# A change to a kernel

A Trainium2 kernel in raw Bass. Each change is traced through the code before it is run; then its result is given, and at the end why.

## The inputs

From the reference program:

~~~python
D_MODEL = 1024
BATCH = 1
SEQ = 512
DEPTH = 1
D_G = D_MODEL // 4
N_GROUPS = 5
D_MIX = N_GROUPS * D_G
N_SUB = 4
HEAD_DIM = D_G // N_SUB
CONV_A = 3
CONV_D = 31
CHUNK = 128
POOL_WINDOWS = (2, 4, 8, 16)
MEM_LEN = 256
LN_EPS = 1e-5
DEEPNORM_ALPHA = (2.0 * DEPTH) ** 0.25
DEEPNORM_BETA = (8.0 * DEPTH) ** -0.25
SPLIT_SIZES = (D_G, D_G, D_G, D_G, D_G, D_G, D_G, D_G, D_G, D_MIX)
D_IN = sum(SPLIT_SIZES)
SPLIT_OFFSETS = tuple(int(o) for o in np.cumsum(SPLIT_SIZES)[:-1])
DEPTH_2 = 2
N_MIXERS = 2
N_MLSTM = (DEPTH_2 + 1) // 2
N_HGRN = DEPTH_2 // 2
CHUNK_2 = 64
M_HEADS = 8
M_DV = D_MODEL // M_HEADS
M_DQK = M_DV // 2
M_QK = M_HEADS * M_DQK
M_V = M_HEADS * M_DV
M_PROJ = 2 * M_QK + 2 * M_V + 2 * M_HEADS
CONV_K = 4
IGATE_CAP = 15.0
HG_EXPAND = 128
HG_HEADS = D_MODEL // HG_EXPAND
HG_DK = HG_EXPAND
HG_DV = D_MODEL // HG_HEADS
HG_PROJ = 2 * HG_HEADS * HG_DK + 2 * D_MODEL
D_FF = 2816
N_EXPERTS = 8
TOP_K = 2
D_FF_EXPERT = D_FF // 2
EPS = 1e-6
NEG = -1e30
def setup_inputs(seed=0):
    out = dict(first_inputs(seed))
    for name, value in second_inputs(seed + 1).items():
        if name != "x":
            out[name + "_2"] = value
    return out
def setup_inputs(seed=0):
    import zlib
    import numpy as np
    out = dict(_drawn_inputs(seed))
    spreads = {}
    factors = {'mem': 3.363,
     'sg_ln_g': 8.0,
     'sg_ln_b': 8.0,
     'sg_b': 4.582,
     'pool_scale': 3.612,
     'cc_dw_b': 8.0,
     'cc_ln_g': 6.406,
     'cc_ln_b': 6.761,
     'w_kv': 3.581,
     'norm1_w_2': 5.624,
     'norm2_w_2': 3.582,
     'final_norm_w_2': 8.894,
     'm_i_bias_2': 8.0,
     'm_conv_b_2': 55.938,
     'm_norm_w_2': 8.0,
     'h_norm_w_2': 8.0}
    for name, (base, spread) in spreads.items():
        noise = np.random.default_rng([zlib.crc32(name.encode()), seed]).standard_normal(out[name].shape)
        drawn = base * np.exp(spread * noise) if base else spread * noise
        out[name] = __import__('jax').numpy.asarray(drawn.astype(out[name].dtype))
    for name, factor in factors.items():
        out[name] = (out[name] * factor).astype(out[name].dtype)
    return out
~~~

## The kernel

This version passes the check below. Parts that the changes do not touch are left out, as marked.

~~~python
import itertools
from contextlib import ExitStack
import concourse.bass as bass
from concourse import mybir
F32 = mybir.dt.float32
U32 = mybir.dt.uint32
ALU = mybir.AluOpType
ACT = mybir.ActivationFunctionType
AX = mybir.AxisListType.X
P = 128
S = 512
ST = S // P
D = 1024
KD = D // P
# ... lines 15 to 21 left out
KE = FFE // P
EXPERTS = 8
# ... lines 24 to 31 left out
CAPS = (CAP, 192, 160, 160, 144, 128, 128, 128)
FIRST = tuple(sum(CAPS[:r]) for r in range(EXPERTS))
# ... lines 34 to 44 left out
def columns(table):
    at, out = 0, {}
# ... lines 47 to 52 left out
class Link:
    def __init__(self, sem):
        self.sem, self.n = sem, 0
    def on(self, eng):
        def step(ins):
            self.n += 1
            ins.then_inc(self.sem, 1)
            eng.wait_ge(self.sem, self.n)
            return ins
        return step
class Stream:
    def __init__(self):
        self.uses, self.last, self.done = [0] * SLOTS, [0] * SLOTS, 0
    def place(self, n, kt, dram, order=None, base=0):
        plan = Plan()
        plan.order = order or list(range(n))
        plan.n, plan.kt, plan.dram, plan.base = n, kt, dram, base
        plan.done = self.done
        plan.uses = list(self.uses)
        plan.free = list(self.last)
# ... lines 73 to 83 left out
def rows(i, n):
    return slice(i * n, (i + 1) * n)
class Chip:
    def __init__(self, nc, ctx):
# ... lines 88 to 90 left out
        self.HN = sb("x_norm", [P, KD, S])
# ... lines 92 to 114 left out
        self.small = sb("small", [P, 64])
# ... lines 116 to 127 left out
        self.ps = ctx.enter_context(nc.psum_tensor("banks", [P, 8, S], F32))
        self.loaded = [self.sem(f"slot{s}_loaded") for s in range(SLOTS)]
        self.blocks_done = self.sem("blocks_done")
        self.evac = self.sem("blocks_out")
        self.vlink, self.alink, self.glink = (Link(self.sem(n)) for n in ("dve_step", "act_step", "pool_step"))
# ... lines 133 to 144 left out
    def sb(self, name, shape, dt=F32):
        return self.ctx.enter_context(self.nc.sbuf_tensor("sb_" + name, shape, dt))
    def sem(self, name):
        return self.ctx.enter_context(self.nc.semaphore(name))
# ... lines 149 to 154 left out
def load_first(m, sp, plan, last=SLOTS, first=0):
    w = plan.kt * P
    for b in range(first, min(last, plan.n)):
        s = plan.slot(b)
        if plan.free[s]:
            sp.wait_ge(m.blocks_done, plan.free[s])
        sp.dma_start(m.ring[:, s, 0:w], plan.dram[plan.order[b]]).then_inc(m.loaded[s], 16)
def load_rest(m, sp, plan):
    w = plan.kt * P
    def load(b, s):
        sp.wait_ge(m.blocks_done, b + (plan.done + 1 - SLOTS))
        sp.dma_start(m.ring[:, s, 0:w], plan.dram[b]).then_inc(m.loaded[s], 16)
    if plan.order != list(range(plan.n)):
        for b in range(SLOTS, plan.n):
            sp.wait_ge(m.blocks_done, b + (plan.done + 1 - SLOTS))
# ... lines 170 to 179 left out
def product(m, pe, plan, block, loop=True, after=None, first=None):
    def one(b, s, use, block=block):
        pe.wait_ge(m.loaded[s], use * 16 + 16 * (plan.uses[s] + 1))
        out = b + (plan.done + 1 - BANKS)
        if not isinstance(out, int) or out > 0:
            pe.wait_ge(m.evac, out)
        block(m.ps[:, s % BANKS, :], m.ring[:, s, :]).then_inc(m.blocks_done, 1)
    turns = plan.n // SLOTS if loop else 0
    if turns and first:
        one(0, 0, 0, first)
        for b in range(1, SLOTS):
            one(b, b, 0)
    if turns > bool(first):
        with pe.Fori(int(bool(first)), turns) as i:
            for s in range(SLOTS):
                one(i * SLOTS + s, s, i)
    for b in range(turns * SLOTS, plan.n):
        one(b, b % SLOTS, b // SLOTS)
        if after:
            after(b)
def by_features(m, act, kt, ready=None):
    def block(bank, w):
        for k in range(kt):
            if ready:
                ready(k)
            last = m.nc.tensor.matmul(bank[:, 0:act.shape[2]], w[:, rows(k, P)], act[:, k, :],
                                      start=(k == 0), stop=(k == kt - 1))
        return last
    return block
# ... lines 209 to 224 left out
        last = m.nc.tensor.matmul(out, lhs(k), rhs(k), start=(k == 0 and not onto), stop=(k == n - 1),
                                  skip_group_check=onto)
# ... lines 227 to 246 left out
class Pairs:
    def __init__(self, m, plan, first, n, act, sums, banks, by_pool, tokens=(), sets=None):
        self.m, self.plan, self.first, self.n, self.act, self.sums, self.banks = m, plan, first, n, act, sums, banks
        self.by_pool, self.tokens, self.next = by_pool, tokens, 0
        self.past = dict(m.past)
        self.kept = 6 if by_pool else 4
        for name, count in (("products", 6 * n), ("partials", self.kept * n), ("combined", 4 * n), ("inputs", 4),
                            ("added", 3 * n)):
            m.past[name] += count
        tile = lambda q, i: m.ring[:, rows(q, HK), D + i * P:D + (i + 1) * P]
        self.sets = sets or (lambda j: (tile(0, 0), (tile(1, 0), tile(1, 1), tile(0, 1))))
        part = lambda q, i: m.ring[:, 4 * q + 2 * i:4 * q + 2 * i + 2, D + 2 * P:D + 3 * P]
        self.of_1, self.of_7, self.of_16 = part(0, 0), part(0, 1), part(1, 0)
        if by_pool:
            self.OF_1, self.OF_7, self.OF_16, self.OF_2, self.OF_165, self.OF_74 = range(1, 7)
        else:
            self.OF_1, self.OF_7, self.OF_16, self.OF_165 = range(1, 5)
# ... lines 264 to 292 left out
    def product(self, pe, j, i):
        m = self.m
        b11, b12, b21, b22 = self.weights(j)
        t1, t2, t4 = self.differences(j)
        s1, s2, s3, s4 = self.sums
        r1, r2, r3 = self.banks(j)
        of = lambda first, half: lambda k: self.act[:, first + k, half]
        tile = lambda w: lambda k: w[:, k, :]
        go = multiply_tokens if j in self.tokens else multiply
        if i + 1 == P1:
            self.wait_loaded(pe, j)
            if j == 0:
                pe.wait_ge(m.evac, self.plan.done + self.first - 1)
            else:
                self.wait_read(pe, j - 1, C11)
            go(m, r1, HK, tile(b11), of(0, LO)).then_inc(m.products, 1)
        elif i + 1 == P7:
            pe.wait_ge(m.combined, self.weights_no(j, T3))
            if j == 0:
                pe.wait_ge(m.inputs, self.past["inputs"] + S3)
                pe.wait_ge(m.evac, self.plan.done + self.first)
            else:
                self.wait_read(pe, j - 1, C21)
            go(m, r2, HK, tile(b12), tile(s3)).then_inc(m.products, 1)
        elif i + 1 == P6:
            pe.wait_ge(m.combined, self.weights_no(j, T2))
            if j == 0:
                pe.wait_ge(m.inputs, self.past["inputs"] + S2)
            pe.wait_ge(m.partials, self.partial_no(j, self.OF_1))
            go(m, r1, HK, tile(t2), tile(s2), onto=True).then_inc(m.products, 1)
        elif i + 1 == P2:
            if j:
                pe.wait_ge(m.evac, self.blocks_no(j - 1))
            go(m, r3, HK, tile(b21), of(HK, LO)).then_inc(m.products, 1)
        elif i + 1 == P5:
            pe.wait_ge(m.partials, self.partial_no(j, self.OF_16))
            go(m, r1, HK, tile(t1), tile(s1), onto=True).then_inc(m.products, 1)
        elif i + 1 == P4:
            pe.wait_ge(m.combined, self.weights_no(j, T4))
            go(m, r2, HK, tile(t4), of(HK, HI), onto=True).then_inc(m.products, 1)
        else:
            if j == 0:
                pe.wait_ge(m.inputs, self.past["inputs"] + S4)
            pe.wait_ge(m.partials, self.partial_no(j, self.OF_165))
            go(m, r1, HK, tile(b22), tile(s4), onto=True).then_inc(m.blocks_done, 2)
# ... lines 338 to 360 left out
    def keep(self, act, j, which, to):
# ... lines 362 to 364 left out
        copy = lambda out, bank: m.nc.scalar.activation(out, self.halves(bank), ACT.Copy).then_inc(m.partials, 1)
# ... lines 366 to 414 left out
class Norm:
    def __init__(self, m, v, ones, sq, std, eps, centred, waits=True, bank=4):
        m.norms += 1
        m.means += centred
        m.waited += waits
        self.k, self.mean_k, self.in_k = m.norms, centred and m.means, waits and m.waited
        self.v, self.ones, self.sq, self.std, self.eps, self.bank = v, ones, sq, std, eps, bank
        self.n = v.shape[1]
# ... lines 423 to 429 left out
        bank, nt = m.ps[:, self.bank, :], self.n
# ... lines 431 to 436 left out
        bank = m.ps[:, self.bank + 1, :]
# ... lines 438 to 449 left out
    def root(self, m, act, load=True):
# ... lines 451 to 454 left out
        m.nc.scalar.activation(self.std, self.std, ACT.Exp, scale=-0.5).then_inc(m.norm_std, 1)
# ... lines 456 to 467 left out
class TokenNorm:
    def __init__(self, m, layer, half, spread=True, sums=True):
        m.rms += sums
        m.rms_spreads += spread
        self.i, self.base, self.sums = m.rms, (m.rms - 1) * KD, (m.rms - 1) * (KD - 1)
        self.spread_n, self.scaled = m.rms_spreads, (m.rms_spreads - 1) * KD
        self.scale, self.shift = scale_of(m, layer, half), shift_of(m, layer, half)
        self.scale_at = layer * 48 + half * 24 + 8
        self.sq = m.W[:, 8:10, :]
        self.acc = m.W[:, 10, :]
        self.std, self.inv = m.small[:, 40:40 + ST], m.small[:, 44:44 + ST]
        self.bank = 6
    def square(self, m, act, k, x, bias=0.0):
        if k >= 2:
            act.wait_ge(m.rms_sum, self.sums + k - 1)
        m.nc.scalar.activation(self.acc if k == 0 else self.sq[:, k % 2, :], x, ACT.Square,
                               bias=bias).then_inc(m.rms_sq, 1)
# ... lines 485 to 501 left out
    def root(self, m, act):
        act.wait_ge(m.rms_stat, self.i)
        m.nc.scalar.activation(self.std, m.ps[:, self.bank, 0:ST], ACT.Sqrt, bias=m.c("eps6")).then_inc(m.rms_std, 1)
# ... lines 505 to 518 left out
    def shift_tiles(self, m, act):
        for k in range(KD):
            act.wait_ge(m.rms_half, self.scaled + k + 1)
            m.nc.scalar.activation(m.HN[:, k, :], m.HN[:, k, :], ACT.Identity,
                                   bias=self.shift(k)).then_inc(m.hn_ready, 1)
    def need(self, m, pe):
        return lambda k: pe.wait_ge(m.hn_ready, self.scaled + k + 1)
def give(eng, ins, sem, count, by=1):
    ins.then_inc(sem, by)
    eng.wait_ge(sem, count)
DA, DGT, XC, XA, BA, CA, V, U, Q, GATE = 0, 2, 4, 6, 8, 10, 12, 14, 16, 18
# ... lines 530 to 532 left out
IN_BLOCKS = [DA, DA + 1, DGT, DGT + 1, Q, Q + 1, V, V + 1, U, U + 1, XC, XC + 1, XA, XA + 1, BA, BA + 1, CA,
# ... lines 534 to 543 left out
def finish_conditioning(m, step, first, last, sums, scales):
    nc = m.nc
    step(nc.vector.tensor_tensor(m.mod[:, 8 * first:8 * last], sums, m.p("ada_b")[:, 8 * first:8 * last], ALU.add))
    for layer, half, w in scales:
        to = layer * 48 + half * 24 + 8
# ... lines 549 to 552 left out
        last = m.nc.tensor.matmul(m.ps[:, bank, c * 8 + j:c * 8 + j + 1], sums[:, rows(j, P)], m.ones[:, 0:1],
                                  start=True, stop=True)
    return last
def stage_first(m, a):
    nc, A, W, ps = m.nc, m.A, m.W, m.ps
# ... lines 558 to 565 left out
    h_in, v, u = A[:, DA:DA + 2, :], A[:, V:V + 2, :], A[:, U:U + 2, :]
# ... lines 567 to 571 left out
    at = {name: b for b, name in enumerate(IN_BLOCKS)}
# ... lines 573 to 577 left out
    pairs = Pairs(m, inn, 0, len(names), m.X, [halves(m.HN[:, 2 * i:2 * i + 2, :]) for i in range(4)],
                  lambda j: tuple(ps[:, bank, 0:HALF] for bank in ((0, 1, 7), (7, 1, 0))[j % 2]), True)
    early = pairs.sets
    pairs.sets = lambda j: early(j) if j < last_pairs else (late_sets(j)[0], late_sets(j)[1:])
# ... lines 582 to 590 left out
    gated = m.sem("first_gated")
# ... lines 592 to 598 left out
    with nc.Block() as block:
        @block.sync
        def _(sp):
# ... lines 602 to 607 left out
            for to, source in ((m.cst[:], a["cst"]), (m.gw[:], a["gw"]), (m.sgw[:], a["sgw"]),
# ... lines 609 to 611 left out
                sp.dma_start(to, source).then_inc(m.s_small, 16)
# ... lines 613 to 616 left out
            def load(b):
                sp.wait_ge(m.blocks_done, inn.done + b + 1 - SLOTS)
# ... lines 619 to 630 left out
            sp.wait_ge(m.blocks_done, kv.done + kv.n)
# ... lines 632 to 639 left out
            sp.wait_ge(m.blocks_done, inn.done + 2 * last_pairs)
# ... lines 641 to 673 left out
        def _(pe):
# ... lines 675 to 784 left out
            pe.wait_ge(gated, len(GATES) - 2)
# ... lines 786 to 789 left out
        def _(act):
# ... lines 791 to 794 left out
            for b in range(4):
                act.wait_ge(m.blocks_done, kv.done + b + 1)
                if b < 2:
                    nc.scalar.activation(kT[:, b, :], ps[:, b, 0:MEM], ACT.Copy).then_inc(m.evac, 1)
                else:
                    nc.scalar.activation(vm[:, :, rows(b - 2, P)],
                                         ps[:, b, 0:2 * P].rearrange("p (t c) -> p t c", c=P),
                                         ACT.Copy).then_inc(m.evac, 1)
# ... lines 803 to 805 left out
            def take(j):
                name = names[j][0]
                how = (ACT.Sigmoid if DGT <= name < XC else ACT.Gelu_apprx_tanh if V <= name < Q else
                       ACT.Silu if name >= GATE else ACT.Copy)
                act.wait_ge(m.added, pairs.added_no(j, C21))
                a, b = tiles(j)
                if j == pairs.n - 1:
                    step(nc.scalar.activation(a, a, how))
                    step(nc.scalar.activation(b[:, HI], b[:, HI], how))
                act.wait_ge(m.blocks_done, pairs.blocks_no(j))
                last = nc.scalar.activation(b[:, LO], pairs.banks(j)[0], how)
                if j == pairs.n - 1:
                    last.then_inc(m.evac, 2)
                    return
                if how != ACT.Copy:
                    step(last)
                    step(nc.scalar.activation(b[:, HI], b[:, HI], how))
                    last = nc.scalar.activation(a, a, how)
                last.then_inc(m.evac, 2)
# ... lines 825 to 896 left out
            for f in range(2):
                last = nc.scalar.activation(conv[:, f, :], conv[:, f, :], ACT.Silu, bias=m.p("cc_b", f),
                                            scale=m.p("cc_g", f))
# ... lines 900 to 908 left out
        def _(dve):
# ... lines 910 to 935 left out
            def scale(j):
# ... lines 937 to 1038 left out
def stage_out(m, a):
    nc, X, W, A, ps = m.nc, m.X, m.W, m.A, m.ps
    plan, m_in = m.plans["out"], m.plans["m_in"]
# ... lines 1042 to 1057 left out
    small = lambda i: m.small[:, 5 * ST + rows(i, ST).start:5 * ST + rows(i, ST).stop]
# ... lines 1059 to 1065 left out
    with nc.Block() as block:
# ... lines 1067 to 1100 left out
        def _(pe):
# ... lines 1102 to 1111 left out
            last.then_inc(m.blocks_done, 1)
# ... lines 1113 to 1158 left out
        def _(dve):
# ... lines 1160 to 1192 left out
            for b in range(KD):
# ... lines 1194 to 1196 left out
                dve.wait_ge(m.blocks_done, plan.done + b + 1)
# ... lines 1198 to 1239 left out
        def _(act):
# ... lines 1241 to 1243 left out
            for i, k in enumerate(order):
# ... lines 1245 to 1250 left out
                if k < KD - 1:
                    last = nc.scalar.activation(gsq[:, i % 2, :] if i else gsq_sum, X[:, k, :], ACT.Square,
                                                scale=m.p("ln_g", k))
                last.then_inc(squared, 1)
            act.wait_ge(spread_in, 1)
            nc.scalar.activation(root, var, ACT.Sqrt, bias=m.c("eps5")).then_inc(rooted, 1)
            act.wait_ge(spread_in, 2)
            nc.scalar.activation(root, var, ACT.Sqrt, bias=m.c("eps6")).then_inc(rooted, 1)
            ln_bias(m, act, 0)
            act.wait_ge(m.s_small, N_SMALL + N_LATER)
def ln_bias(m, act, k):
    act.wait_ge(m.ln_rows, 1)
    m.nc.scalar.activation(m.ln_tmp[:, k % 2, :], m.ps[:, 3, :], ACT.Identity, bias=m.p("ln_b", k),
                           scale=m.ln_minus_g[:, k:k + 1]).then_inc(m.ln_biased, 1)
def ln_tile(m, dve, k):
    step, x = m.vlink.on(dve), m.X[:, k, :]
# ... lines 1267 to 1280 left out
M_BLOCKS = M_FIRST + [block for pair in M_PAIRS for block in pair]
# ... lines 1282 to 1285 left out
def out_piece(m, pe, plan, act_in, b, ks, kt=KD):
# ... lines 1287 to 1290 left out
        last = m.nc.tensor.matmul(m.ps[:, b % BANKS, :], m.ring[:, s, rows(k, P)], act_in[:, k, :], start=(k == 0),
                                  stop=(k == kt - 1))
    if ks[-1] == kt - 1:
        last.then_inc(m.blocks_done, 1)
def add_to_residual(m, dve, plan, gate):
    for b in range(plan.n):
        dve.wait_ge(m.blocks_done, plan.done + b + 1)
        m.nc.vector.scalar_tensor_tensor(m.X[:, b, :], m.ps[:, b % BANKS, :], gate(b), m.X[:, b, :], ALU.mult,
                                         ALU.add).then_inc(m.evac, 1)
# ... lines 1300 to 1319 stand in the diff
        w = self.w.rearrange("p (k c) -> p k c", c=P)
        scales = m.mod[:, first:first + KD].unsqueeze(2).broadcast_to([P, KD, P])
        m.nc.gpsimd.tensor_tensor(w, w, scales, ALU.mult).then_inc(self.steps, 1)
    def product(self, m, pe, first, last):
        if first == 0:
            pe.wait_ge(self.steps, WEIGHTED)
        for k in range(first, last):
            pe.wait_ge(m.evac, self.done(k))
            made = m.nc.tensor.matmul(m.ps[:, self.bank, :], self.w[:, rows(k, P)], m.X[:, k, :], start=(k == 0),
                                      stop=(k == KD - 1), skip_group_check=True)
        if last == KD:
            made.then_inc(m.blocks_done, 1)
def stage_m(m):
    nc, A, W, ps = m.nc, m.A, m.W, m.ps
    plan, out = m.plans["m_in"], m.plans["m_out"]
    norm_in, norm_out = m.norm_after["out"], m.norm_after["m_out"]
    unnormed = m.unnormed = Unnormed(m, "ffn_first", m.plans["ffn_up"], norm_out,
                                     lambda k: m.plans["m_out"].done + max(k, BANKS) + 1, 0, 62)
    at = {name: b for b, name in enumerate(M_BLOCKS)}
    out_of = lambda kind, h: plan.done + at[kind, h] + 1
# ... lines 1340 to 1350 left out
    pairs = Pairs(m, plan, len(M_FIRST), len(M_PAIRS), m.HN,
                  [halves(t) for t in (A[:, 2:4, :], A[:, 6:8, :], A[:, 20:22, :], A[:, 22:24, :])],
                  lambda j: tuple(ps[:, bank, 0:HALF] for bank in ((0, 1, 5), (5, 1, 0))[j % 2]), True,
                  tokens=[j for j, pair in enumerate(M_PAIRS) if pair[0][0] == "v"])
# ... lines 1355 to 1369 left out
    with nc.Block() as block:
# ... lines 1371 to 1378 left out
        def _(pe):
# ... lines 1380 to 1396 left out
            need = norm_in.need(m, pe)
# ... lines 1398 to 1406 left out
            last.then_inc(m.blocks_done, 1)
            pe.wait_ge(m.loaded[1], 16 * (plan.uses[1] + 1))
            by_features(m, m.HN, KD)(ps[:, 1, :], m.ring[:, 1, :]).then_inc(m.blocks_done, 1)
# ... lines 1410 to 1459 left out
        def _(act):
            step = m.alink.on(act)
            def take(kind, h):
                act.wait_ge(m.blocks_done, out_of(kind, h))
                nc.scalar.activation(raw(convs.index((kind, h))), ps[:, at[kind, h], :], ACT.Copy).then_inc(m.evac, 1)
            def take_pair(j):
# ... lines 1466 to 1469 left out
                act.wait_ge(m.blocks_done, pairs.blocks_no(j))
# ... lines 1471 to 1492 left out
            for k in range(KD):
# ... lines 1494 to 1498 left out
                nc.scalar.activation(m.HN[:, k, :], m.HN[:, k, :], ACT.Identity,
                                     bias=norm_in.shift(k)).then_inc(m.hn_ready, 1)
# ... lines 1501 to 1610 left out
        def _(dve):
# ... lines 1612 to 1703 left out
            norm_out.invert(m, dve)
def stage_ffn(m):
    nc, A, W, X, HN, ps = m.nc, m.A, m.W, m.X, m.HN, m.ps
    up, down = m.plans["ffn_up"], m.plans["ffn_down"]
    norm, norm_out = m.norm_after["m_out"], m.norm_after["ffn_down"]
# ... lines 1709 to 1713 left out
    act, work, normed = flat(A[:]), flat(W[:]), flat(HN[:])
# ... lines 1715 to 1717 left out
    gated = m.spare[:, 0, :]
    chunk = [flat(A[:, 22 + 2 * i:24 + 2 * i, :]) for i in range(FFN_CHUNKS)]
    sums = [flat(A[:, 28 + 2 * i:30 + 2 * i, :]) for i in range(2)]
    w_dn, a_dn = KE * P, KE * HALF
    s_dn = [by_half(work[:, 0:a_dn]), by_half(work[:, a_dn:2 * a_dn]), by_half(normed[:, 0:a_dn]),
            by_half(work[:, 2 * a_dn:3 * a_dn])]
# ... lines 1724 to 1729 stand in the diff
    group_pair = lambda c: (c * KD + KD - 1) // per + 2
    silu, gate_in = (m.sem("ffn_" + n) for n in ("silu", "gate_summed"))
    products, partials, combined, inputs, past = m.products, m.partials, m.combined, m.inputs, dict(m.past)
# ... lines 1733 to 1736 left out
    for name, n in (("products", 6 * (last + outs)), ("partials", 4 * (last + outs)), ("combined", 4 * (last + outs)),
                    ("inputs", 8)):
        m.past[name] += n
    bank = lambda j, i: ps[:, 3 * (j % 2) + i, 0:HALF]
    with nc.Block() as block:
        @block.sync
        def _(sp):
            def load(b):
                sp.wait_ge(m.blocks_done, up.done + b + 1 - SLOTS)
# ... lines 1746 to 1760 left out
            load_first(m, sp, down)
            load_rest(m, sp, down)
            load_first(m, sp, m.plans["h_in"])
        @block.tensor
        def _(pe):
            def pair(j, plan, blocks, n, b11, b12, b21, b22, t1, t2, t3, t4, a11, a12, a22, s1, s2, s3, s4):
# ... lines 1767 to 1776 left out
                    pe.wait_ge(inputs, past["inputs"] + 4 * (j == pairs) + S2)
                pe.wait_ge(partials, partial_no(j, OF_1))
                multiply(m, r1, n, t2, s2, onto=True).then_inc(products, 1)
# ... lines 1780 to 1785 stand in the diff
                multiply(m, r2, n, t4, a22, onto=True).then_inc(products, 1)
                if j in (1, pairs):
                    pe.wait_ge(inputs, past["inputs"] + 4 * (j == pairs) + S4)
                pe.wait_ge(partials, partial_no(j, OF_165))
                multiply(m, r1, n, b22, s4, onto=True).then_inc(m.blocks_done, len(blocks))
            def up_pair(j):
# ... lines 1792 to 1794 left out
                of = lambda first, half: lambda k: HN[:, first + k, half]
# ... lines 1796 to 1798 left out
            def down_pair(i):
                j = pairs + i
                pe.wait_ge(m.evac, up.done + 2 * last if i == 0 else down.done + 4 * (i - 1))
                tile = lambda w: lambda k: w[:, rows(k, P)]
                of = lambda first, half: lambda k: A[:, first + k, half]
                b11, b21, b12, b22 = (tile(m.ring[:, down.slot(4 * i + n), :]) for n in range(4))
                t1, t2, t4 = (tile(t) for t in t_dn)
                pair(j, down, range(4 * i, 4 * i + 4), KE, b11, None, b21, b22, t1, t2, b12, t4, of(0, LO), of(KE, LO),
                     of(KE, HI), *(lambda k, s=s: s[:, k, :] for s in s_dn))
            need = norm.need(m, pe)
            m.unnormed.product(m, pe, UNNORMED, KD)
            up.wait_loaded(m, pe, 1)
            for k in range(KD):
                need(k)
                end = nc.tensor.matmul(ps[:, 1, :], m.ring[:, up.slot(1), rows(k, P)], HN[:, k, :], start=(k == 0),
                                       stop=(k == KD - 1))
            end.then_inc(m.blocks_done, 1)
            for j in range(1, pairs):
                up_pair(j)
                for c in range(late):
                    if group_pair(c) == j:
                        pe.wait_ge(m.acc_ready, EARLY_GROUPS + c + 1)
# ... lines 1821 to 1827 stand in the diff
            def keep(j, part, i, number, product):
                act.wait_ge(products, product_no(j, product))
                nc.scalar.activation(part, bank(j, i), ACT.Copy).then_inc(partials, 1)
            def silu_of(j):
                act.wait_ge(gate_in, j)
                nc.scalar.activation(gated, gated, ACT.Silu).then_inc(silu, 1)
            norm.shift_tiles(m, act)
            act.wait_ge(m.blocks_done, up.done + 1)
            nc.scalar.activation(gated, ps[:, 0, :], ACT.Copy).then_inc(m.unnormed.steps, 1)
            act.wait_ge(m.unnormed.steps, NORMED)
            nc.scalar.activation(gated, gated, ACT.Silu, bias=m.unnormed.bias).then_inc(silu, 1)
            for j in range(1, pairs):
                of_1, of_7, of_16, of_165 = parts_up[j % 2]
                keep(j, of_1, 0, OF_1, P1)
                keep(j, of_7, 1, OF_7, P7)
                if j > 1:
                    silu_of(j - 1)
# ... lines 1845 to 1848 left out
            for i in range(outs):
                j = pairs + i
                of_1, of_7, of_16, of_165 = parts_dn
                if i:
                    act.wait_ge(m.evac, down.done + 4 * i)
                keep(j, of_1, 0, OF_1, P1)
                keep(j, of_7, 1, OF_7, P7)
                if i:
                    norm_out.square(m, act, 2 * i - 2, X[:, 2 * i - 2, :])
                keep(j, of_16, 0, OF_16, P6)
# ... lines 1859 to 1864 stand in the diff
            norm_out.root(m, act)
        @block.gpsimd
        def _(pool):
# ... lines 1868 to 1876 left out
            for j in range(1, pairs):
                for b in (2 * j, 2 * j + 1):
                    up.wait_loaded(m, pool, b)
                if j > 2:
                    pool.wait_ge(m.blocks_done, up.done + 2 * (j - 1))
# ... lines 1882 to 1885 left out
            for i in range(outs):
                for b in range(4 * i, 4 * i + 4):
                    down.wait_loaded(m, pool, b)
                if i:
                    pool.wait_ge(products, product_no(pairs + i - 1, P5))
                b11, b21, b12, b22 = (m.ring[:, down.slot(4 * i + n), 0:w_dn] for n in range(4))
                combine(pairs + i, b11, b12, b21, b22, *t_dn)
                if i > 1:
# ... lines 1894 to 1899 stand in the diff
            step = m.vlink.on(dve)
            def combine(a11, a12, a21, a22, s1, s2, s3, s4, base, only=None):
                made = lambda a, b, out, op, n: give(dve, nc.vector.tensor_tensor(out, a, b, op), inputs,
# ... lines 1903 to 1918 left out
            def multiply_up(j):
                dve.wait_ge(silu, j + 1)
                dve.wait_ge(m.blocks_done, up.done + 2 * j + 2)
                if j == 0:
                    give(dve, nc.vector.tensor_tensor(A[:, 0, :], gated, ps[:, 1, :], ALU.mult), m.evac, up.done + 2, 2)
                    return
                give(dve, nc.vector.tensor_tensor(A[:, j, LO], gated[:, LO], bank(j, 0), ALU.mult), m.evac,
                     up.done + 2 * j + 1)
                give(dve, nc.vector.tensor_tensor(A[:, j, HI], gated[:, HI], parts_up[j % 2][3], ALU.mult), m.evac,
                     up.done + 2 * j + 2)
            def later(j):
                return [n for n in range(per * (j - 1), per * j) if n < late * KD]
            norm.scale_tiles(m, dve)
            dve.wait_ge(m.hn_ready, norm.scaled + KD)
            combine(HN[:, 0:HK, LO], HN[:, HK:, LO], HN[:, 0:HK, HI], HN[:, HK:, HI], *s_up, 0)
            dve.wait_ge(m.unnormed.steps, COPIED)
            give(dve, nc.vector.tensor_tensor(gated, gated, ps[:, 7, :], ALU.mult), m.unnormed.steps, NORMED)
            for j in range(1, pairs):
                of_1, of_7, of_16, of_165 = parts_up[j % 2]
                todo = iter(later(j))
                multiply_up(j - 1)
                for n in itertools.islice(todo, 1):
                    conditioning(n)
                dve.wait_ge(products, product_no(j, P2))
                dve.wait_ge(partials, partial_no(j, OF_1))
                step(nc.vector.tensor_tensor(gated[:, LO], bank(j, 2), of_1, ALU.add))
# ... lines 1945 to 1949 left out
                give(dve, nc.vector.tensor_tensor(gated[:, HI], bank(j, 1), of_16, ALU.add), gate_in, j)
# ... lines 1951 to 1959 left out
            def add(d, half, value, done=0):
                x = X[:, d, half]
                made = nc.vector.scalar_tensor_tensor(x, value, gate(d), x, ALU.mult, ALU.add)
                if done:
                    give(dve, made, m.evac, down.done + done, 2)
                else:
                    step(made)
            for i in range(outs):
# ... lines 1968 to 1979 left out
                dve.wait_ge(m.blocks_done, down.done + 4 * i + 4)
                add(2 * i + 1, LO, bank(j, 0), 4 * i + 4)
                if i == 0:
                    at = 48 + 24
# ... lines 1984 to 1999 left out
H_BLOCKS = H_FIRST + [block for pair in H_PAIRS for block in pair] + list(H_LAST.values())
# ... lines 2001 to 2005 left out
def stage_h(m):
    nc, A, W, ps = m.nc, m.A, m.W, m.ps
    plan, out = m.plans["h_in"], m.plans["h_out"]
    norm, norm_out = m.norm_after["ffn_down"], m.norm_after["h_out"]
    at = {name: b for b, name in enumerate(H_BLOCKS)}
# ... lines 2011 to 2020 left out
    q_of, b_of, v_of, g_of, k_of = (lambda h: A[:, h, :], lambda h: A[:, 8 + h % 4, :], lambda h: A[:, 12 + h % 4, :],
# ... lines 2022 to 2035 left out
    pairs = Pairs(m, plan, len(H_FIRST), len(H_PAIRS), m.HN,
# ... lines 2037 to 2039 left out
    tile_of = {"q": q_of, "f": b_of, "v": v_of, "g": g_of}
# ... lines 2041 to 2043 left out
    VALUES, BETWEEN, NORMED = 3, 5, 6
# ... lines 2045 to 2047 left out
    with nc.Block() as block:
# ... lines 2049 to 2054 left out
        def _(pe):
            by_feature = by_features(m, m.HN, KD)
            def project(kind, h):
                b = at[kind, h]
                s = b % SLOTS
# ... lines 2060 to 2066 stand in the diff
                pe.wait_ge(cross_out, h + 1)
                pe.wait_ge(m.evac, out_of("v", h))
                if h:
                    pe.wait_ge(m.norm_std, norms[h - 1].k)
# ... lines 2071 to 2150 left out
        def _(act):
            step = m.alink.on(act)
            def take(kind, h):
                act.wait_ge(m.blocks_done, out_of(kind, h))
                bank = ps[:, at[kind, h] % 2, :]
                if kind == "f":
                    step(nc.scalar.activation(k_of(h), bank, ACT.Sigmoid, scale=-1.0))
                    nc.scalar.activation(b_of(h), bank, ACT.Sigmoid).then_inc(m.evac, 1)
                else:
                    nc.scalar.activation(tile_of[kind](h), bank, ACT.Silu).then_inc(m.evac, 1)
            def take_pair(j):
                (kind_a, h_a), (kind_b, h_b) = H_PAIRS[j]
                a, b = tiles(j)
                act.wait_ge(m.blocks_done, pairs.blocks_no(j))
                act.wait_ge(m.added, pairs.added_no(j, C21))
                if kind_b == "v":
                    nc.scalar.activation(b[:, LO], pairs.banks(j)[0], ACT.Copy).then_inc(m.evac, 2)
# ... lines 2168 to 2172 left out
                if kind_a == "f":
                    step(nc.scalar.activation(k_of(h_a), a, ACT.Sigmoid, scale=-1.0))
                    nc.scalar.activation(a, a, ACT.Sigmoid).then_inc(m.evac, 2)
                else:
                    nc.scalar.activation(a, a, ACT.Silu).then_inc(m.evac, 2)
            def keep(h, j, first=0, last=2):
                which = {P1: pairs.OF_1, P7: pairs.OF_7, P6: pairs.OF_16, P5: pairs.OF_165}
                for n, i in beside(h, j)[first:last]:
                    if i + 1 == P3:
                        take_pair(n)
                        if H_PAIRS[n][0][0] != "v":
                            load_exponentials()
                    elif i + 1 in which and (n, i + 1) != (1, P1):
                        pairs.keep(act, n, which[i + 1], tiles(n))
            def load_exponentials():
                nc.scalar.preload_act_table_set("natural_log_exp_and_others")
            def logs(h):
                act.wait_ge(log_in, h + 1)
                step(nc.scalar.activation(lo_of(h), lo_of(h), ACT.Ln, scale=1.0 / LN_EDGE))
                give(act, nc.scalar.activation(b_of(h), b_of(h), ACT.Ln), log_out, h + 1)
            def decays(h, j):
# ... lines 2194 to 2197 left out
                step(nc.scalar.activation(e[:, :, 0:half], e[:, :, 0:half], ACT.Exp, scale=-1.0))
                give(act, nc.scalar.activation(e[:, :, half:], e[:, :, half:], ACT.Exp), e_ready, n)
            def edges(h):
                b = b_of(h)
                step(nc.scalar.activation(eq[:, P:], b[:, P:], ACT.Exp))
                for t in range(ST - 1):
                    last = nc.scalar.activation(ek[:, rows(t, P)], b[:, rows(t, P)], ACT.Exp, scale=-1.0,
                                                bias=b[:, (t + 1) * P - 1:(t + 1) * P])
# ... lines 2206 to 2208 left out
            def take_cross(h):
                act.wait_ge(cross_done, h + 1)
                if h:
                    act.wait_ge(head_done, h)
                give(act, nc.scalar.activation(W[:, 12:14, :].rearrange("p a c -> p (a c)")[:, 0:6 * P],
# ... lines 2214 to 2223 stand in the diff
            decays(0, 1)
            decays(0, 2)
            take("f", 1)
            load_exponentials()
            decays(0, 3)
            logs(1)
            take("g", 0)
            load_exponentials()
# ... lines 2232 to 2235 left out
            for h in range(HEADS):
# ... lines 2237 to 2249 left out
                if (h, 2) in H_LAST:
                    take(*H_LAST[h, 2])
                    load_exponentials()
# ... lines 2253 to 2315 left out
        def _(dve):
# ... lines 2317 to 2331 left out
            def take(h, j):
                n = h * LEVELS + j
                dve.wait_ge(level_done, n + 1)
                mask, got = m.lvl[:, j:j + 1, :].broadcast_to([P, ST, P]), ps[:, 2 + n % 2, :]
                if j:
                    last = nc.vector.copy_predicated(late4(atts[h % 2], j), late4(mask, j), dense4(got, j))
                else:
                    last = nc.vector.copy_predicated(atts[h % 2], mask, tile4(got))
                give(dve, last, level_out, n + 1)
# ... lines 2341 to 2357 left out
            def add(h, j):
                which = {P2: C11, P5: C22, P4: C21}
                for n, i in beside(h, j):
# ... lines 2361 to 2366 stand in the diff
            dve.wait_ge(lb_exp, 1)
            step(nc.vector.reciprocal(oml, ex))
            step(nc.vector.tensor_tensor(ex, ex, oml, ALU.mult))
# ... lines 2370 to 2374 left out
            for h in range(HEADS):
                q, k = q_of(h), k_of(h)
# ... lines 2377 to 2379 left out
                else:
                    take(h - 1, LEVELS - 1)
                step(nc.vector.memset(atts[h % 2], 0.0))
                take(h, 0)
                finishes = 1 if h == HEADS - 1 else 3
                for j in range(1, LEVELS):
                    if j > 1:
                        times(h, j)
                        take(h, j - 1)
# ... lines 2389 to 2416 left out
def stage_moe(m, a):
    nc, A, W, ps = m.nc, m.A, m.W, m.ps
    norm, final = m.norm_after["h_out"], m.norm_after["moe"]
# ... lines 2420 to 2432 left out
    top1, top2, at, slot1, slot2 = (col(i) for i in range(5))
# ... lines 2434 to 2441 left out
    up, down = 2 * KE, KD
    total = up + down
    done = m.stream.done
# ... lines 2445 to 2463 left out
    need = [-(-(FIRST[r] + CAPS[r]) // P) for r in range(EXPERTS)]
# ... lines 2465 to 2477 left out
    after = KD * ROWS + KE * CAP
    again = m.norm_after["late"]
    final.scale = again.scale = lambda k: m.p("final", k)
    final.bank = again.bank = 4
# ... lines 2482 to 2521 left out
    with nc.Block() as block:
# ... lines 2523 to 2574 left out
        def _(sp):
            sp.wait_ge(ids, 1)
            def body(p):
                with sp.Fori(0, EXPERTS) as r:
                    e = sp.value_load(m.table[0:1, bass.ds(r + (over_at + 1), 1)], min_val=0, max_val=EXPERTS - 1)
                    for b in range(total):
                        s = b % SLOTS
                        prev = b - SLOTS if b >= SLOTS else (used[s] - 1) * SLOTS + s - total
                        sp.wait_ge(m.blocks_done, p * per_pass + r * total + (done + prev + 1))
# ... lines 2584 to 2586 left out
            def store(norm):
                for k in range(KD):
                    sp.wait_ge(m.rms_half, norm.scaled + k + 1)
                    sp.dma_start(a["out"][:, k, :], m.HN[:, k, :]).then_inc(m.stored, 16)
# ... lines 2591 to 2596 left out
        def _(pe):
# ... lines 2598 to 2607 left out
            nc.tensor.matmul(ps[:, 5, 0:(ST + 1) * EXPERTS], m.c("before"), both_of(ST + 1), start=True, stop=False)
# ... lines 2609 to 2623 left out
            def body(p):
# ... lines 2625 to 2633 left out
                def turn_result(r):
                    pe.wait_ge(m.evac, p * per_pass + (r * total + done + total))
                    pe.wait_ge(turned_out, p * GATHERS + (need[min(r + 1, EXPERTS - 1)] - 1))
# ... lines 2637 to 2648 left out
                for r in range(EXPERTS):
# ... lines 2650 to 2652 left out
                    else:
                        pe.wait_ge(turned_out, p * GATHERS + (need[r] - 1))
# ... lines 2655 to 2658 left out
                    for b in range(total):
# ... lines 2660 to 2685 left out
                        last.then_inc(m.blocks_done, 1)
# ... lines 2687 to 2739 left out
        def _(act):
            for t in range(ST):
                act.wait_ge(row_ready, t + 1)
                give(act, nc.scalar.activation(x_rows[:, t, :].rearrange("p (a c) -> p a c", c=S),
                                               ps[:, 2 * (t % 2):2 * (t % 2) + 2, :], ACT.Copy,
                                               scale=norm.inv[:, t:t + 1]), row_out, t + 1)
                act.dma_start(m.d_rows[rows(t, P), :], x_rows[:, t, :]).then_inc(row_stored, 16)
            for k in range(KD):
                act.wait_ge(x0_made, k + 1)
                nc.scalar.activation(xT[:, k, 0:CAP], ps[:, x0_banks[k % len(x0_banks)], 0:CAP], ACT.Identity,
                                     bias=norm.shift(k), scale=norm.scale(k)).then_inc(x0_out, 1)
            act.wait_ge(exp_in, 1)
            give(act, nc.scalar.activation(w2, w2, ACT.Exp), exp_out, 1)
            def body(p):
# ... lines 2754 to 2760 left out
                def take_result(r):
# ... lines 2762 to 2765 left out
                    nc.scalar.activation(main, ps[:, 4:6, :], ACT.Copy).then_inc(y_copied, 1)
                    if closes_group(r):
                        nc.scalar.activation(rest[0:width], ps[0:width, 6:8, :], ACT.Copy).then_inc(y_copied, 1)
# ... lines 2769 to 2785 left out
                for r in range(EXPERTS):
                    base, cap = r * total + done, CAPS[r]
                    closing = first_pass(p) and r == last_rank
                    for j in range(KE):
                        if j == 2 and 0 < r <= turned_ranks:
                            take_result(r - 1)
                        if j == 2 and closing:
                            act.wait_ge(slots_turned, 1)
                            nc.scalar.activation(slots_last, ps[:, 6, :], ACT.Copy).then_inc(slots_out, 1)
                        act.wait_ge(m.blocks_done, p * per_pass + (base + 2 * j + 1))
# ... lines 2796 to 2802 left out
                    for d in range(down - closing):
# ... lines 2804 to 2806 left out
                        act.wait_ge(m.blocks_done, p * per_pass + (base + b + 1))
                        if r < turned_ranks:
                            to = yT[:, d, 0:P]
                            nc.scalar.activation(tails[:, d, tail_at[r]:tail_at[r] + cap - P], ps[:, b % BANKS, P:cap],
                                                 ACT.Copy)
                        else:
                            to = rows_of(r)[:, rows(d, P)]
                            if d == 0:
                                rows_free(r)
                        nc.scalar.activation(to, ps[:, b % BANKS, 0:P], ACT.Copy).then_inc(m.evac, 1)
# ... lines 2817 to 2838 left out
            def inverse_root():
# ... lines 2840 to 2843 left out
                for i, sem in ((0, m.rms_inv), (1, m.rms_std)):
                    nc.scalar.activation(inverse[:, rows(i, DG)], inverse[:, rows(i, DG)], ACT.Exp,
                                         scale=-0.5).then_inc(sem, 1)
# ... lines 2847 to 2854 left out
        def _(dve):
# ... lines 2856 to 2927 left out
            for t in range(ST):
                to = last_slots[:, rows(t, P)]
# ... lines 2930 to 2972 left out
            def body(p):
                for r in range(EXPERTS):
                    base, cap = r * total + done, CAPS[r]
                    closing = first_pass(p) and r == last_rank
                    for j in range(KE):
                        dve.wait_ge(silu, p * (KE * EXPERTS) + (r * KE + j + 1))
                        dve.wait_ge(m.blocks_done, p * per_pass + (base + 2 * j + 2))
# ... lines 2980 to 2983 left out
                    if closing:
# ... lines 2985 to 2988 left out
                        dve.wait_ge(m.blocks_done, base + total)
# ... lines 2990 to 3005 left out
        m.plans = {name: stream.place(n, kt, a["w_" + name], ORDERS.get(name), BASES.get(name, 0))
                   for name, n, kt in STREAM if "w_" + name in a}
# ... lines 3008 to 3021 left out
def lay_out(np, i):
# ... lines 3023 to 3066 left out
    down = i["ffn_w_down_2"][0].reshape(2, KE, P, KD, P).transpose(3, 0, 2, 1, 4)
# ... lines 3068 to 3084 left out
~~~

## The check

Each version is built for the chip and then run in the instruction-level simulator with its race detector on. The run must end, and the outputs must be finite and agree with the reference within bounds. A version can fail by a data race, a semaphore race, a deadlock, NaN or inf, wrong values, a read of memory that it has not written, or a refusal by the build. The simulator fills memory that was never written with NaN and refuses most reads of bytes that still belong to an earlier tile.

## Change 1, to the kernel above

~~~diff
--- before.py
+++ after.py
@@ -1300,20 +1300,21 @@
 UNNORMED = 3
 BIASED, WEIGHTED, COPIED, NORMED = range(1, 5)
 class Unnormed:
-    def __init__(self, m, name, plan, norm, done, bank, at):
-        self.plan, self.norm, self.done, self.bank = plan, norm, done, bank
+    def __init__(self, m, name, plan, norm, done, bank, at, bias_bank=5):
+        self.plan, self.norm, self.done, self.bank, self.bias_bank = plan, norm, done, bank, bias_bank
         self.steps = m.sem(name + "_steps")
         self.w = m.ring[:, plan.slot(0), 0:D]
         self.bias = m.small[:, at:at + 1]
     def bias_of(self, m, pe):
         self.plan.wait_loaded(m, pe, 0)
         for k in range(KD):
-            last = m.nc.tensor.matmul(m.ps[:, 5, 0:1], self.w[:, rows(k, P)], self.norm.shift(k), start=(k == 0),
+            last = m.nc.tensor.matmul(m.ps[:, self.bias_bank, 0:1], self.w[:, rows(k, P)], self.norm.shift(k), start=(k == 0),
                                       stop=(k == KD - 1))
         last.then_inc(self.steps, 1)
-    def take_bias(self, m, act):
+    def take_bias(self, m, act, to=None, sign=1.0):
         act.wait_ge(self.steps, BIASED)
-        m.alink.on(act)(m.nc.scalar.activation(self.bias, m.ps[:, 5, 0:1], ACT.Copy))
+        m.alink.on(act)(m.nc.scalar.activation(self.bias if to is None else to, m.ps[:, self.bias_bank, 0:1], ACT.Copy,
+                                               scale=sign))
     def scale_weights(self, m, pool):
         pool.wait_ge(self.steps, BIASED)
         first = self.norm.scale_at
@@ -1724,6 +1725,9 @@
     t_dn = [act[:, 22 * S + i * w_dn:22 * S + (i + 1) * w_dn] for i in range(3)]
     parts_dn = quarters(normed[:, a_dn:a_dn + 4 * HALF])
     norm_out.sq, norm_out.acc = m.spare[:], work[:, 3 * a_dn:3 * a_dn + S]
+    unnormed = m.unnormed_h = Unnormed(m, "h_first", m.plans["h_in"], norm_out,
+                                       lambda k: down.done + max(2 * (k + 1), 12), 0, 61, 7)
+    m.minus_bias = m.small[:, 63:64]
     late, per = GROUPS - EARLY_GROUPS, 3
     pairs, outs = KF, KD // 2
     last = pairs - 1
@@ -1780,6 +1784,8 @@
                 if j == pairs:
                     pe.wait_ge(m.evac, down.done)
                 multiply(m, r3, n, b21, a12).then_inc(products, 1)
+                if j == pairs + outs - 1:
+                    unnormed.bias_of(m, pe)
                 pe.wait_ge(partials, partial_no(j, OF_16))
                 multiply(m, r1, n, t1, s1, onto=True).then_inc(products, 1)
                 pe.wait_ge(combined, weights_no(j, T4))
@@ -1821,7 +1827,9 @@
                         spread_group(m, sums[c % 2], 6, c).then_inc(m.acc_done, 1)
             for i in range(outs):
                 down_pair(i)
+            unnormed.product(m, pe, 0, 2)
             norm_out.stat_of_sums(m, pe)
+            unnormed.product(m, pe, 2, UNNORMED)
             norm_out.spread(m, pe)
         @block.scalar
         def _(act):
@@ -1859,6 +1867,8 @@
                 if i:
                     norm_out.square(m, act, 2 * i - 1, X[:, 2 * i - 1, :])
                 keep(j, of_165, 0, OF_165, P5)
+            unnormed.take_bias(m, act)
+            unnormed.take_bias(m, act, m.minus_bias, -1.0)
             for k in (KD - 2, KD - 1):
                 act.wait_ge(m.evac, down.done + 2 * (k + 1))
                 norm_out.square(m, act, k, X[:, k, :])
@@ -1894,6 +1904,8 @@
                     norm_out.add(m, pool, 2 * i - 4)
                     norm_out.add(m, pool, 2 * i - 3)
             for k in range(KD - 4, KD - 1):
+                if k == KD - 2:
+                    unnormed.scale_weights(m, pool)
                 norm_out.add(m, pool, k)
         @block.vector
         def _(dve):
@@ -2060,7 +2072,10 @@
                 pe.wait_ge(m.loaded[s], 16 * (plan.uses[s] + b // SLOTS + 1))
                 if b >= 2:
                     pe.wait_ge(m.evac, plan.done + b - 1)
-                make = by_feature if b else by_features(m, m.HN, KD, norm.need(m, pe))
+                if b == 0:
+                    m.unnormed_h.product(m, pe, UNNORMED, KD)
+                    return
+                make = by_feature if b > 1 else by_features(m, m.HN, KD, norm.need(m, pe))
                 make(ps[:, b % 2, :], m.ring[:, s, :]).then_inc(m.blocks_done, 1)
             def values(h):
                 pe.wait_ge(level_out, (h + 1) * LEVELS)
@@ -2214,10 +2229,14 @@
                                                ps[:, 4:6, :].rearrange("p a c -> p (a c)")[:, 0:6 * P], ACT.Copy),
                      cross_out, h + 1)
             norm.shift_tiles(m, act)
+            act.wait_ge(m.blocks_done, plan.done + 1)
+            nc.scalar.activation(b_of(0), ps[:, 0, :], ACT.Copy).then_inc(m.unnormed_h.steps, 1)
+            act.wait_ge(m.unnormed_h.steps, NORMED)
+            step(nc.scalar.activation(k_of(0), b_of(0), ACT.Sigmoid, bias=m.minus_bias, scale=-1.0))
+            nc.scalar.activation(b_of(0), b_of(0), ACT.Sigmoid, bias=m.unnormed_h.bias).then_inc(m.evac, 1)
+            load_exponentials()
             act.wait_ge(lb_in, 1)
             give(act, nc.scalar.activation(ex, ex, ACT.Exp), lb_exp, 1)
-            take("f", 0)
-            load_exponentials()
             logs(0)
             take("q", 0)
             load_exponentials()
@@ -2361,6 +2380,8 @@
                     if i + 1 in which:
                         pairs.add(dve, n, which[i + 1], tiles(n))
             norm.scale_tiles(m, dve)
+            dve.wait_ge(m.unnormed_h.steps, COPIED)
+            give(dve, nc.vector.tensor_tensor(b_of(0), b_of(0), ps[:, 7, :], ALU.mult), m.unnormed_h.steps, NORMED)
             dve.wait_ge(m.hn_ready, norm.scaled + KD)
             combine_inputs(m, dve, nc.vector, m.HN, pairs.sums, pairs.past["inputs"])
             give(dve, nc.vector.tensor_tensor(ex, m.p("lb"), m.p("lb"), ALU.subtract), lb_in, 1)
~~~

### Trace

1. The diff, in order.
- `Unnormed` gains `bias_bank=5`. `bias_of` and `take_bias` use that bank, and `take_bias` gains `to` and `sign`.
- `stage_ffn` builds `unnormed_h`: plan `h_in`, result bank 0, `small` column 61, bias bank 7. It also names `minus_bias`, column 63.
- PE runs `bias_of` inside the last down pair, after the P2 product.
- PE runs `product(0, 2)`, the statistic, `product(2, 3)`, then the spread.
- Act takes the bias twice before the last two squares.
- Pool scales the weights before `add(6)`.
- `stage_h`: PE finishes k = 3..7 for block 0, and block 1 takes over the `need` waits.
- Act replaces `take("f", 0)` by copy, a wait for `NORMED` and two sigmoids, all ahead of `lb_in`.
- DVE multiplies `b_of(0)` by bank 7.

2. The old user of `Unnormed` passes `..., 0, 62)`, so `bias_bank` stays 5. `to` defaults to None and `sign` to 1.0, so a Copy with scale 1.0 leaves the old values unchanged. The new call `0, 61, 7` binds bank 0, column 61 and bias bank 7.

3. Which banks are live at the last down pair? `bank` is `3 * (j % 2) + i`. A holds 22 activation tiles before `t_dn` at `22 * S`, so `pairs` = 22, and `outs` = 4. The last j is 25, odd, using banks 3, 4, 5; j = 24 uses 0, 1, 2. The condition `j == pairs + outs - 1` is met only at 25. Bank 7 is outside both sets, and bank 6 holds the statistic and the conditioning groups.

4. Can the later spread overwrite bank 7 before Act has read the bias? Both `take_bias` calls wait `BIASED` and go through `alink`, which waits for completion. Act then does squares 6 and 7 and `root`. The spread needs the inverse derived from that root. Both reads therefore finish first.

5. Can bank 0 be written while its old sums are being read? `done(k)` is `down.done + max(2 * (k + 1), 12)`. For k = 0, 1, 2 this is 12: pairs i = 0, 1, 2 have been evacuated, including j = 24 in bank 0. Act's copies of that pair precede, since DVE consumes them. For k = 5 it is 12, for k = 6 it is 14, for k = 7 it is 16. Act uses the same `down.done + 2 * (k + 1)` before squaring tile k, so X tiles are final too.

6. Are shift and scale in `mod` ready at `bias_of`? Conditioning work on DVE appears in up pairs. The last down pair starts with a wait of `down.done + 4 * (3 - 1)` = 8, the evacuation of i = 1, which DVE issues later than the up pairs. Helpers on DVE use `step`, which waits for completion. Pool reads scale only after `BIASED`, so it inherits this order. The finishing lines themselves are partly left out.

7. Can the weights be loaded in time? `bias_of` calls `wait_loaded(m, pe, 0)`. The sync queue runs `load_first(m, sp, down)`, `load_rest(m, sp, down)`, then `load_first` of `h_in`, whose block 0 waits `plan.free[0]`. `project` in `stage_h` uses `s = b % SLOTS`, so `h_in` block 0 is in slot 0. With 8 slots and down starting at slot 0, blocks 0 and 8 use slot 0; block 8 belongs to i = 2, so the load is released before the last pair.
If `BASES` starts down at slot 4, block 12 would hold slot 0 and the load would wait for the same pair that waits for it, a hang. `SLOTS`, `BASES` and `slot` are left out, so this cannot be decided from printed lines. It remains the main risk.

8. Semaphore `h_first_steps`: PE makes 1, Pool 2, Act 3, DVE 4. Pool waits for 1, PE for 2 before product k = 0. Act's copy follows block completion, which followed `WEIGHTED`. DVE waits 3, and Act waits 4. The increments form one chain, so no threshold can be met by a different one.

9. Does Pool's position close a cycle? Pool reaches `scale_weights` after `add(4)` and `add(5)`. `add(5)` needs square 5. Act reaches square 6 after `take_bias`, needing PE's bias, evacuation 14 and additions 0..4. PE does the bias before P6/P5/P4/P3 of the pair end without needing Pool's scaling. Square 7 waits for 6 additions, namely 0..5, all before `scale_weights`. The PE wait on `WEIGHTED` comes after the last pair. No cycle appears. Correction: P1, P7, P6 and P2 precede the bias, and P5, P4 and P3 follow it; the conclusion is the same.

10. Pool rewrites slot 0 in SBUF after PE's bias matmuls complete, and PE reads it after `WEIGHTED`. In `stage_h`, the last product increments `blocks_done` once, so the reload of slot 0 still waits. Pool touches only SBUF.

11. Accumulation in bank 0 spans the statistic and the spread. The Trainium skill states that a first matmul clears written bits for its own bank; the statistic is in bank 6 and the spread in bank 7. Only k = 0 has start, k = 7 has stop, and no printed `stage_h` matmul enters bank 0 before block 0 ends.

12. Does DVE's read of bank 7 come too late in `stage_h`? `f` is evacuated only after Act waits `NORMED`. A pair with j = 0 waits evacuation `done + first - 1`; block 2 waits `done + 1`. Those, and anything derived from the logs, follow NORMED. Block 1 uses bank 1.

13. Act and DVE order in `stage_h`: DVE scales tiles, Act shifts them, PE needs no HN for block 0. Act copies, DVE multiplies, Act forms both sigmoids. Then DVE waits `hn_ready`, later gives `lb_in`, and Act waits for that afterwards. The moved `lb_in` closes no loop. `k_of(0)` finishes before `b_of(0)` is overwritten because of `step`. DVE's multiply has one PSUM input, which is legal.

14. Values: X times scaled weights, times the inverse root, plus W·shift equals the former projection; the negative sigmoid uses scale -1 and minus bias, so it is sigmoid of -(x + b). Both match the removed `take`.

15. Columns 61 and 63 of `small` sit beside 62; `std` and `inv` take 40..47. Other late users of `small` are left out.

16. Apart from the left-out lines named in steps 6, 7 and 15, printed orders close the race and value questions traced above. The riskiest access is the block 0 weight read inside the last down pair; the slot release at i = 2 closes it if down starts at slot 0, and otherwise a hang would come first. The forecast is a pass, with that hang as the main alternative.

Verdict before the run: it passes the check (chance of passing: 68 in 100).

### Result

The version deadlocked.

~~~text
DeadlockException: Deadlock detected!
simulate(): machine quiescent with 44 timeline(s) still parked — deadlock:
  core 0 I-10560: parked on SemWait { wait: SyncWait { sync_type: semaphore, id: 196, ant_name: Some("h_first_steps"), wait_mode: sem_ge_imm, wait_value: Some(6), wait_reg: None }, receive_overhead_ns: 11 }
  core 0 I-7689: parked on SemWait { wait: SyncWait { sync_type: semaphore, id: 108, ant_name: Some("blocks_done"), wait_mode: sem_ge_imm, wait_value: Some(135), wait_reg: None }, receive_overhead_ns: 0 }
  core 0 I-7780: parked on SemWait { wait: SyncWait { sync_type: semaphore, id: 109, ant_name: Some("blocks_out"), wait_mode: sem_ge_imm, wait_value: Some(133), wait_reg: None }, receive_overhead_ns: 29 }
  core 0 I-9216: parked on SemWait { wait: SyncWait { sync_type: semaphore, id: 196, ant_name: Some("h_first_steps"), wait_mode: sem_ge_imm, wait_value: Some(6), wait_reg: None }, receive_overhead_ns: 8 }
[cut]
~~~

## Trying a fix

The message parks two timelines on `h_first_steps` at 6, though only four increments exist: `bias_of`, `scale_weights`, Act's copy and DVE's multiply. The module's `NORMED` is 4, but `stage_h` holds `VALUES, BETWEEN, NORMED = 3, 5, 6`, so its local 6 shadows it. The change added `act.wait_ge(m.unnormed_h.steps, NORMED)` and DVE's `give(..., m.unnormed_h.steps, NORMED)`. DVE increments to 4, then waits for 6, and Act waits for 6 before its sigmoids. The waits on `blocks_done` 135 and `blocks_out` 133 are likely downstream; the list is cut. A repair can make both thresholds 4. `COPIED` is not rebound in printed lines, so `COPIED + 1` does. Renaming the local would touch left-out uses. `stage_ffn` shows no such rebinding.

~~~diff
--- before.py
+++ after.py
@@ -2232,5 +2232,5 @@
             act.wait_ge(m.blocks_done, plan.done + 1)
             nc.scalar.activation(b_of(0), ps[:, 0, :], ACT.Copy).then_inc(m.unnormed_h.steps, 1)
-            act.wait_ge(m.unnormed_h.steps, NORMED)
+            act.wait_ge(m.unnormed_h.steps, COPIED + 1)
             step(nc.scalar.activation(k_of(0), b_of(0), ACT.Sigmoid, bias=m.minus_bias, scale=-1.0))
             nc.scalar.activation(b_of(0), b_of(0), ACT.Sigmoid, bias=m.unnormed_h.bias).then_inc(m.evac, 1)
@@ -2382,5 +2382,5 @@
             norm.scale_tiles(m, dve)
             dve.wait_ge(m.unnormed_h.steps, COPIED)
-            give(dve, nc.vector.tensor_tensor(b_of(0), b_of(0), ps[:, 7, :], ALU.mult), m.unnormed_h.steps, NORMED)
+            give(dve, nc.vector.tensor_tensor(b_of(0), b_of(0), ps[:, 7, :], ALU.mult), m.unnormed_h.steps, COPIED + 1)
             dve.wait_ge(m.hn_ready, norm.scaled + KD)
             combine_inputs(m, dve, nc.vector, m.HN, pairs.sums, pairs.past["inputs"])
~~~

Both waits become 4, which DVE's multiply reaches after the bias, weights and copy. Act then forms the sigmoids and evacuates block 0, while DVE goes on to `combine_inputs` and `lb_in`. No increment, tile or bank changes. What remains is anything the hang hid: a left-out user of columns 61 or 63 of `small`, or of banks 0 and 7 early in `stage_h`. The run already got past the last down pair, so the slot release of step 7 holds. Chance of passing: 88 in 100.

The patched version passed the check.

The pass bears out that the wait at 6 was the fault and that both waits are met at 4; the patched version was not run on a chip. The patch cures the fault and gives up neither overlap nor any part of the change. "Renaming the local would touch left-out uses" is a guess, since apart from the two uses that the change added no use of that local is printed. `COPIED + 1` ties the threshold to the order of the module's constants.

## Why change 1 failed

The deciding rule is Python scoping: a name assigned in `stage_h` hides the module's name in the whole function and in the engine blocks nested in it. In the kernel before the change no printed `stage_h` code used the module's `NORMED`, so the shadowing did no harm; `stage_ffn` shows no local of that name.

A chip would hang too (not run): the Trainium skill on debugging hangs lists unsatisfiable semaphore waits as a cause.

The trace in hindsight. Step 8 went wrong: "DVE waits 3, and Act waits 4." It took 4 from the module's `range(1, 5)` without resolving the name where it is used, though the rebinding stands printed in `stage_h`, above both added uses. It also leaves out that `give` itself waits on the count.

Step 13 leans on the same value: the order "Act copies, DVE multiplies, Act forms both sigmoids" never reaches the sigmoids. That the moved `lb_in` closes no loop holds, but a wait above the total of the increments needs no loop to stick.

Steps 7 and 16 put the main hang risk at the slot release. Act's added wait comes after `act.wait_ge(m.blocks_done, plan.done + 1)`, so with Act parked there, block 0 was finished and that hang did not occur; the pass of the patched version bears this out. The "8 slots" of step 7 rests on no printed value.

To carry over. When a change uses a module-level constant as a semaphore threshold inside a function, look for an assignment of the same name in that function and in the functions around it. Compare the value that results with the number of increments that the wait is meant to follow: above the total it hangs, and too low it may let the wait pass early.
